# A change to a kernel

A Trainium2 kernel in Tile. Each change is traced through the code before it is run; then its result is given, and at the end why.

## The inputs

From the reference program:

~~~python
D_MODEL = 1024
BATCH = 1
SEQ = 2048
DEPTH = 1
HEAD_DIM = D_MODEL // 16
ATTN_HEADS = 6
ATTN_WIDTH = ATTN_HEADS * HEAD_DIM
ATTN_PATTERNS = ((128, 1), (512, 4), (2048, 16))
HEADS_PER_PATTERN = ATTN_HEADS // len(ATTN_PATTERNS)
CONV_GROUPS = 4
CONV_WIDTH = CONV_GROUPS * HEAD_DIM
CONV_TAPS = 31
LRU_HEADS = 6
LRU_WIDTH = LRU_HEADS * HEAD_DIM
LRU_CONV_TAPS = 4
LRU_C = 8.0
MIX_WIDTH = ATTN_WIDTH + CONV_WIDTH + LRU_WIDTH
D_FF = 4 * D_MODEL
RMS_EPS = 1e-6
LN_EPS = 1e-5
Q0 = 0
K0 = Q0 + ATTN_WIDTH
V0 = K0 + ATTN_WIDTH
CA0 = V0 + ATTN_WIDTH
CG0 = CA0 + CONV_WIDTH
LG0 = CG0 + CONV_WIDTH
LX0 = LG0 + LRU_WIDTH
IN_COLS = LX0 + LRU_WIDTH
kernel_name = "hymba_style_conv_dilattn_rglru_block"
_drawn_inputs = setup_inputs
def setup_inputs(seed: int = 0) -> dict:
    key = jax.random.key(seed)
    ks = jax.random.split(key, 20)
    n = jax.random.normal
    f32 = jnp.float32
    x = n(ks[0], (BATCH, SEQ, D_MODEL), f32)
    norm1_g = 1.0 + 0.02 * n(ks[1], (DEPTH, D_MODEL), f32)
    w_in = n(ks[2], (DEPTH, D_MODEL, IN_COLS), f32) * D_MODEL ** -0.5
    conv_dw_w = n(ks[3], (DEPTH, CONV_TAPS, CONV_WIDTH), f32) * CONV_TAPS ** -0.5
    conv_dw_b = 0.02 * n(ks[4], (DEPTH, CONV_WIDTH), f32)
    conv_ln_g = 1.0 + 0.02 * n(ks[5], (DEPTH, CONV_WIDTH), f32)
    conv_ln_b = 0.02 * n(ks[6], (DEPTH, CONV_WIDTH), f32)
    lru_conv_w = n(ks[7], (DEPTH, LRU_CONV_TAPS, LRU_WIDTH), f32) * LRU_CONV_TAPS ** -0.5
    lru_conv_b = 0.02 * n(ks[8], (DEPTH, LRU_WIDTH), f32)
    blk = LRU_WIDTH // LRU_HEADS
    lru_wa = n(ks[9], (DEPTH, LRU_HEADS, blk, blk), f32) * blk ** -0.5
    lru_ba = 0.02 * n(ks[10], (DEPTH, LRU_WIDTH), f32)
    lru_wx = n(ks[11], (DEPTH, LRU_HEADS, blk, blk), f32) * blk ** -0.5
    lru_bx = 0.02 * n(ks[12], (DEPTH, LRU_WIDTH), f32)
    a_c = jax.random.uniform(ks[13], (DEPTH, LRU_WIDTH), f32, 0.9, 0.999)
    a0 = a_c ** (1.0 / LRU_C)
    lru_lambda = jnp.log(a0) - jnp.log1p(-a0)
    w_out = n(ks[14], (DEPTH, MIX_WIDTH, D_MODEL), f32) * MIX_WIDTH ** -0.5
    norm2_g = 1.0 + 0.02 * n(ks[15], (DEPTH, D_MODEL), f32)
    w_up = n(ks[16], (DEPTH, D_MODEL, D_FF), f32) * D_MODEL ** -0.5
    w_down = n(ks[17], (DEPTH, D_FF, D_MODEL), f32) * D_FF ** -0.5
    final_g = 1.0 + 0.02 * n(ks[18], (D_MODEL,), f32)
    return {"x": x, "norm1_g": norm1_g, "w_in": w_in, "conv_dw_w": conv_dw_w, "conv_dw_b": conv_dw_b,
            "conv_ln_g": conv_ln_g, "conv_ln_b": conv_ln_b, "lru_conv_w": lru_conv_w, "lru_conv_b": lru_conv_b,
            "lru_wa": lru_wa, "lru_ba": lru_ba, "lru_wx": lru_wx, "lru_bx": lru_bx, "lru_lambda": lru_lambda,
            "w_out": w_out, "norm2_g": norm2_g, "w_up": w_up, "w_down": w_down, "final_g": final_g}
def setup_inputs(seed=0):
    import zlib
    import numpy as np
    out = dict(_drawn_inputs(seed))
    spreads = {}
    factors = {'norm1_g': 5.126,
     'conv_dw_b': 31.836,
     'conv_ln_g': 59.464,
     'conv_ln_b': 64.0,
     'lru_ba': 21.866,
     'lru_bx': 43.41,
     'norm2_g': 10.456,
     'final_g': 25.334,
     'lru_conv_b': 5.156}
    for name, (base, spread) in spreads.items():
        noise = np.random.default_rng([zlib.crc32(name.encode()), seed]).standard_normal(out[name].shape)
        drawn = base * np.exp(spread * noise) if base else spread * noise
        out[name] = __import__('jax').numpy.asarray(drawn.astype(out[name].dtype))
    for name, factor in factors.items():
        out[name] = (out[name] * factor).astype(out[name].dtype)
    return out
~~~

## The kernel

This version passes the check below. Parts that the changes do not touch are left out, as marked.

~~~python
import numpy as np
import concourse.bass as bass
import concourse.tile as tile
from concourse import mybir
F32 = mybir.dt.float32
F32R = mybir.dt.float32r
AF = mybir.ActivationFunctionType
OP = mybir.AluOpType
PSUM = bass.MemoryType.PSUM
P = 128
D = 1024
S = 2048
HS = 1024
NB = 512
KT = D // P
F = 4096
HD = 64
KH = KT // 2
TCKW = {"schedule_with_timeline_sim": False}
FT = F // P
NSET = FT // 2
MEAN = 256.0 / D
RMS_EPS = 1e-6
LN_EPS = 1e-5
TAPS = 31
LTAPS = 4
PATTERNS = ((128, 1), (512, 4), (2048, 16))
MASK = -1.0e30
LOW = -10_000_000
Q_T, K_T, V_T, CA_T, CG_T, LG_T, LX_T = 0, 3, 6, 9, 11, 13, 16
MIX_ORDER = [3, 4, 5, 6, 7, 0, 1, 2]
COLUMN_ORDER = ([11, 9, 12, 10, 0, 3, -1, 1, 4, 2, 5, 16, 13, 17, 14, 18, 15],
                [11, 9, 12, 10, 0, 3, 1, 4, 2, 5, 16, 13, 17, -1, 14, 18, 15])
VW = 3 * P
A11, A12, A22, S1, S2, S3, S4, A21 = range(8)
OUT_SHARE, UP_SHARE, DOWN_SHARE = 0.7, 1.0, 1.0
T_AT = ((2, 3), (16, 17), (8, 9), (10, 11), (12, 13), (14, 15))
S_AT = ((0, 1), (4, 5), (6, 7), (18, 19), (20, 21), (22, 23))
PRODUCTS = (1, 2, 7, 6, 4, 5, 3)
MOVING = {1: A11, 2: A12, 7: S3, 6: S2, 4: A22, 5: S1, 3: S4}
VEC = {}
# ... lines 42 to 47 left out
BX_AT = _n
VEC_N = _n + 3
CONST_N = 6 * 256 + P
def shape_constants():
# ... lines 52 to 54 left out
    j = np.arange(P)[None, :]
    for g, (window, dil) in enumerate(PATTERNS):
        if g < 2:
            prev, prev_ok = i + P - j, (i + P - j) <= window // dil
# ... lines 59 to 63 left out
        for h in range(2):
            s = slopes[2 * g + h]
            for n, (dist, ok) in enumerate(((prev, prev_ok), (own, own_ok))):
                bias = -s * (dil * dist).astype(np.float32)
                at = (2 * g + h) * 256 + n * P
# ... lines 69 to 71 left out
def body(tc, xt, w_in, w_v, w_out, w_up, w_down, vecs, lru_wa, lru_wx, consts, g_row, out, out_rows):
    nc = tc.nc
    pools = {}
    def pool(name, bufs, space=None, **kw):
        if space is not None:
            kw["space"] = space
        cm = tc.tile_pool(name=name, bufs=bufs, **kw)
        pools[name] = cm
        return cm.__enter__()
    def close(*names):
        for name in names:
            pools.pop(name).__exit__(None, None, None)
# ... lines 84 to 86 left out
    pool("edge", 1, side="right").tile([P, 8], F32, name="edge")
# ... lines 88 to 90 left out
    rounded = [(xa if i < 6 else xb).tile([P, 4 * HS], F32R, name=f"rounded{i}") for i in range(7)]
# ... lines 92 to 95 left out
    def X(i):
        return rounded[i // 4][:, i % 4 * HS:(i % 4 + 1) * HS]
    def ring(tiles):
        at = [0]
        def take():
            at[0] += 1
            return tiles[(at[0] - 1) % len(tiles)]
        return take
    slot = ring([X(i) for i in range(24)])
    wide_ring = ring([X(24 + i // 2)[:, i % 2 * NB:(i % 2 + 1) * NB] for i in range(8)])
    tmp_tile = ring([fp.tile([P, NB], F32, name=f"tmp{i}") for i in range(3)])
    raw_tile = ring([fp.tile([P, NB], F32, name=f"raw{i}") for i in range(5)])
    row_tile = ring([fp.tile([P, HS], F32, name=f"row{i}") for i in range(2)])
    def z_tile():
        return zp.tile([P, HS], F32, name="z", tag="Z")
    def wide_tile():
        return wp.tile([P, HS + 32], F32, name="wide", tag="W")
    def work(h):
        return wide_tile() if h == 0 else mtile()
    def mtile():
        return mp.tile([P, 544], F32, name="m", tag="M")
    def work_pair(h):
        if h == 0:
            t = wp.tile([P, HS + 32], F32R, name="wr", tag="W")
            return t[:, :NB], t[:, NB:HS]
        return tuple(mp.tile([P, 544], F32R, name="mr", tag="M")[:, :NB] for _ in range(2))
    taken = [0]
    def main_bank():
        taken[0] += 1
        return pm.tile([P, NB], F32, name="mm", tag="mm")
    def mix_bank():
        return px.tile([P, NB], F32, name="mb", tag="mb")
    def conv_bank():
        return pc.tile([P, NB], F32, name="cb", tag="cb")
    def low():
        return tc.high_priority(offset=LOW)
    def first():
        return tc.high_priority()
# ... lines 134 to 150 left out
    ident = cst.tile([P, P], F32, name="ident")
    ones_d = cst.tile([P, P], F32, name="ones_d")
    ones_cr = cst.tile([P, P], F32R, name="ones_cr")
    vec = cst.tile([P, VEC_N], F32, name="vec")
# ... lines 155 to 160 left out
    nc.vector.tensor_copy(warm[:, :NB].rearrange("p (j n) -> p j n", j=4), fill.unsqueeze(1).to_broadcast([P, 4, P]))
    warm_bank = conv_bank()
    for _ in range(9):
        nc.tensor.matmul(warm_bank, warm[:, :P], warm[:, :NB], start=True, stop=True)
    eps_r = cst.tile([P, 1], F32, name="eps_r")
    nc.gpsimd.memset(eps_r, RMS_EPS)
    eps_l = cst.tile([P, 1], F32, name="eps_l")
    nc.gpsimd.memset(eps_l, LN_EPS)
    rcol = [cst.tile([P, HS // P], F32, name=f"rcol{h}") for h in range(2)]
    root = cst.tile([P, 16], F32, name="root")
    first_sums = root[:, 8:12]
    splus = cst.tile([P, 16], F32, name="splus")
    stat = [cst.tile([P, 96], F32, name=f"stat{h}") for h in range(2)]
    ncol = [cst.tile([P, 48], F32, name=f"ncol{h}") for h in range(2)]
    def v(name, i=0, n=1):
        at = VEC[name][0] + i
        return vec[:, at:at + n]
    def setup():
        raw = wide_tile()[:, :3 * P]
        for m, w in enumerate((lru_wa, lru_wx)):
            for j in range(2):
                at = (m + j) % 2 * HD
# ... lines 183 to 185 left out
        split(raw, gh, gl)
        for part, a in enumerate((gh, gl)):
            nc.sync.dma_start(gates_w.rearrange("t p n -> p t n")[:, :, part * P:(part + 1) * P],
                              a.bitcast(F32).rearrange("p (t n) -> p t n", t=3))
        zero = cst.tile([P, 32], F32, name="zero")
# ... lines 191 to 213 left out
        for i in nc.cur_bb.bb.instructions[mark:]:
            if i.engine in late:
                tc.add_manual_dep(i, late[i.engine].name, mybir.DependencyInfo(
                    mybir.DependencyClass.NoSync, mybir.DependencyReason.DATA), reason="late")
    def split(raw, h, l, scale=None):
        if scale is None:
            nc.scalar.copy(h, raw)
            nc.vector.tensor_sub(l, raw, h.bitcast(F32))
        else:
            nc.scalar.activation(h, raw, AF.Copy, scale=scale)
            nc.vector.scalar_tensor_tensor(l, raw, scale, h.bitcast(F32), op0=OP.mult, op1=OP.subtract)
    def load_w(src, rest=None):
# ... lines 226 to 228 left out
        if rest is None:
            nc.sync.dma_start(raw, src)
            split(raw, h, l)
            return h, l
        def part(c, cast):
            nc.sync.dma_start(raw[:, c], src[:, c])
            cast(h[:, c], raw[:, c])
            nc.vector.tensor_sub(l[:, c], raw[:, c], h[:, c].bitcast(F32))
        part(slice(0, P), nc.vector.tensor_copy)
        rest.append(lambda: part(slice(P, n), nc.scalar.copy))
        return h, l
    def products(banks, w, n, a, first_, last_):
        wh, wl = w
        ah, al = a
        sl = slice(n * P, (n + 1) * P)
        for b, bank in enumerate(banks):
            cols = slice(b * NB, (b + 1) * NB)
            nc.tensor.matmul(bank, wh[:, sl], ah[:, cols], start=first_, stop=False)
        for b, bank in enumerate(banks):
            cols = slice(b * NB, (b + 1) * NB)
            nc.tensor.matmul(bank, wh[:, sl], al[:, cols], start=False, stop=False)
        for b, bank in enumerate(banks):
            cols = slice(b * NB, (b + 1) * NB)
            nc.tensor.matmul(bank, wl[:, sl], ah[:, cols], start=False, stop=last_)
    def sum_squares(sq, k, blk, src):
        cols = slice(blk * NB, (blk + 1) * NB)
        if k == 0:
            nc.scalar.activation(sq[:, cols], src, AF.Square)
        else:
            t = tmp_tile()
            if last_square[0] is None or k < 3:
                last_square[0] = nc.scalar.activation(t, src, AF.Square)
            else:
                nc.scalar.activation(t, src, AF.Square)
            nc.vector.tensor_add(sq[:, cols], sq[:, cols], t)
    def total(bank, ones, pair):
        h, l = pair
        with first():
            nc.tensor.matmul(bank, ones, h, start=True, stop=False)
            nc.tensor.matmul(bank, ones, l, start=False, stop=True)
    def quarter_mean(bank, pair):
        nc.tensor.matmul(bank, ones_cr, pair[0], start=True, stop=False)
        nc.tensor.matmul(bank, ones_cr, pair[1], start=False, stop=True)
# ... lines 272 to 284 left out
    def project(src, group, acts, nk, evac, hook=None):
        banks = [[main_bank() if i < 2 else mix_bank() for _ in range(2)] for i in range(len(group))]
        w = {}
        rest = None if len(acts) else []
        if not len(acts):
            acts.between = lambda: w.update({i: load_w(src(t, 0), rest) for i, t in enumerate(group)})
        for k in range(nk):
            while len(acts) < k + 1:
# ... lines 293 to 295 left out
            if rest and not k:
                for b in range(2):
                    cols = slice(b * NB, (b + 1) * NB)
                    for x, y in ((0, 0), (0, 1), (1, 0)):
                        for i in range(len(group)):
                            nc.tensor.matmul(banks[i][b], w[i][x][:, :P], acts[0][y][:, cols], start=x + y == 0, stop=False)
            for i, t in enumerate(group if k or rest is None else ()):
                if k % 4 == 0 and (k or i not in w):
                    w[i] = load_w(src(t, k // 4), None if k else rest)
# ... lines 305 to 309 left out
            while len(acts) < (min(k + 2, nk) if k < 4 else nk):
                acts.more()
        for i, t in enumerate(group):
            evac(t, banks[i])
    last_x = [None]
    late = {}
    last_square = [None]
    def inproj(h, after=None):
        sq = row_tile()
        class Acts(list):
            between = None
            def more(self):
# ... lines 322 to 345 left out
        def norm():
            for blk in range(2):
                cols = slice(blk * NB, (blk + 1) * NB)
                pair = [X((8 if h else 16) + i)[:, cols] for i in range(2)]
                split(sq[:, cols], *pair)
                bank = main_bank() if h else (mix_bank, conv_bank)[blk]()
                with first():
                    quarter_mean(bank, pair)
                    nc.scalar.activation(r1[:, cols], bank, AF.Sqrt, bias=eps_r, scale=MEAN)
                    nc.vector.reciprocal(r1[:, cols], r1[:, cols])
# ... lines 356 to 358 left out
        def evac(t, banks):
            z = z_tile()
            for b, bank in enumerate(banks):
                cols = slice(b * NB, (b + 1) * NB)
                r = r1[:, cols]
# ... lines 364 to 397 left out
        def project_v():
            if h == 0:
                with tc.issue_after(last_x[0].ins):
                    nc.sync.dma_start(ident, consts[:, 6 * 256:])
            nc.sync.dma_start(rscr[tok].rearrange("(a n) -> a n", a=1), r1[0:1, :])
            rows = raw_tile()[0:8, 0:P]
            nc.sync.dma_start(rows, rscr[tok].rearrange("(c p) -> c p", p=P))
            bank = (main_bank if h else conv_bank)()
            nc.tensor.transpose(bank[:, 0:HS // P], rows, ident[0:8, 0:8])
            nc.scalar.copy(rcol[h], bank[:, :HS // P])
            for c0 in range(0, HS // P, 4):
                banks = [main_bank()[:, :VW] for _ in range(4)]
                loaded = {}
                for k, part in [(k, half) for half in ((0, 1), (2, 3)) for k in range(2)] + [(k, range(4)) for k in range(2, KT)]:
                    if k not in loaded:
                        loaded[k] = load_w(w_v[k])
                    wh, wl = loaded[k]
                    ah, al = acts[k]
                    for i in part:
                        bank = banks[i]
                        c = slice((c0 + i) * P, (c0 + i + 1) * P)
                        nc.tensor.matmul(bank, ah[:, c], wh, start=k == 0, stop=False)
                        nc.tensor.matmul(bank, ah[:, c], wl, start=False, stop=False)
                        nc.tensor.matmul(bank, al[:, c], wh, start=False, stop=k == KT - 1)
                for i, bank in enumerate(banks):
                    c = c0 + i
                    if i % 2 == 0:
# ... lines 425 to 427 left out
                    nc.sync.dma_start(vscr[h * HS + c * P:h * HS + (c + 1) * P, :], o)
        for n, grp in enumerate(cols_):
            if grp[0] < 0:
                project_v()
# ... lines 432 to 439 left out
    def loads(h):
        return nc.gpsimd if h else nc.sync
    def stores(h):
        return nc.gpsimd if h else nc.sync
    def after_all(ins, earlier):
        for i in earlier:
            tc.add_manual_dep(ins, i.name, mybir.DependencyInfo(
                mybir.DependencyClass.NoSync, mybir.DependencyReason.DATA), reason="after")
    def conv_taps(t0, n, early, tiles=(0, 1)):
        tile_, q = wide_tile if early else mtile, nc.sync if early else nc.gpsimd
# ... lines 450 to 456 left out
        for k in range(TAPS):
            for t, u, a in zip(tiles, us, ys):
                w = v("conv_dw_w", t * TAPS + k)
                if k == 0:
# ... lines 461 to 466 left out
    def conv_norm(t0, yc, early):
# ... lines 468 to 475 left out
        yield 0
        bank = conv_bank()
        mark = len(nc.cur_bb.bb.instructions)
        total(bank, ones_cr, pair)
        if early:
            after_all(nc.cur_bb.bb.instructions[mark], ready)
        yield 0
        for a in yc:
# ... lines 484 to 494 left out
        yield 0
        bank = conv_bank()
        mark = len(nc.cur_bb.bb.instructions)
        total(bank, ones_cr, pair)
        if early:
            after_all(nc.cur_bb.bb.instructions[mark], ready)
        yield 0
        nc.scalar.activation(s, bank, AF.Sqrt, bias=eps_l)
        nc.vector.reciprocal(s, s)
        yield 3.3
        for t, a in enumerate(yc):
            nc.vector.tensor_mul(a, a, s)
            nc.scalar.activation(a, a, AF.Silu, scale=v("conv_ln_g", t), bias=v("conv_ln_b", t))
        yield 1.4
        for t, a in enumerate(yc):
            q.dma_start(mscr[3 + t][:, t0:t0 + NB], a)
        yield 0
    def conv_whole(t0, n, early):
        ys = yield from conv_taps(t0, n, early)
        for c in range(0, n, NB):
            yield from conv_norm(t0 + c, [a[:, c:c + NB] for a in ys], early)
    def conv_ahead(t0):
        a, = yield from conv_taps(t0, HS, True, (0,))
        nc.sync.dma_start(cscr, a)
    def conv_rest(t0):
        for c in range(0, HS, NB):
            other = mtile()[:, :NB]
            nc.gpsimd.dma_start(other, cscr[:, c:c + NB])
            a, = yield from conv_taps(t0 + c, NB, False, (1,))
            yield from conv_norm(t0 + c, [other, a], False)
    state = cst.tile([P, 3], F32, name="state")
    rows_asked = []
    def mtile_r():
        return mp.tile([P, 544], F32R, name="mr", tag="M")[:, :NB]
    def lru_mixer(h):
        n = HS if h == 0 else NB
        early, sigmoids = {}, []
        if h == 0:
            early = dict(enumerate(work_pair(h)))
            for t in early:
                loads(h).dma_start(early[t][:, :2 * P].bitcast(F32), gates_w[t])
        for t0 in range(h * HS, (h + 1) * HS, n):
            for t in range(3):
                x = work(h)
                if t in early:
                    gw = early[t]
                else:
                    gw = mtile_r()
                asked = loads(h).dma_start(x[:, :n + 3], lscr[t][:, t0 + 29:t0 + n + 32])
                if h == 0:
                    rows_asked.append(asked.ins)
                if t not in early:
                    loads(h).dma_start(gw[:, :2 * P].bitcast(F32), gates_w[t])
                u = work(h)[:, :n]
                if h:
                    yield 0
                    yield 0
                nc.vector.tensor_scalar(u, x[:, 0:n], v("lru_conv_w", t * LTAPS), v("lru_conv_b", t), op0=OP.mult, op1=OP.add)
                for k in range(1, LTAPS):
                    if k == 2:
                        yield 1.3
                    nc.vector.scalar_tensor_tensor(u, x[:, k:k + n], v("lru_conv_w", t * LTAPS + k), u, op0=OP.mult, op1=OP.add)
                yield 1.5
                r, i = work(h)[:, :n], work(h)[:, :n]
                split_, readies = [], []
                for c in range(0, n, NB):
                    mark = len(nc.cur_bb.bb.instructions)
                    split_.append(work_pair(h))
                    split(u[:, c:c + NB], *split_[-1])
                    readies.append(nc.cur_bb.bb.instructions[mark:])
                    yield 0.7
                    yield 0
                for c, (uh, ul) in zip(range(0, n, NB), split_):
                    gate_banks = conv_bank(), mix_bank()
                    heads = slice(0, HD), slice(HD, P)
                    with first():
                        for part, (y, to) in enumerate(((uh, 0), (ul, 0), (uh, 1))):
                            for j, (bank, jp) in enumerate(zip(gate_banks, heads)):
                                gate = nc.tensor.matmul(bank, gw[jp, to * P:(to + 1) * P], y[jp], start=part == 0, stop=part == 2)
                                if h == 0 and part + j:
                                    after_all(gate.ins, [last_gate])
                                last_gate = gate.ins
                                if h == 0 and part + j == 0:
                                    after_all(gate.ins, readies[c // NB] + sigmoids[-1:])
                    for j, (bank, jp) in enumerate(zip(gate_banks, heads)):
                        other = heads[1 - j]
                        nc.scalar.activation(r[jp, c:c + NB], bank[jp], AF.Sigmoid, bias=v("lru_ba", t)[jp])
                        nc.scalar.activation(i[jp, c:c + NB], bank[other], AF.Sigmoid, bias=vec[other, BX_AT + t:BX_AT + t + 1])
                        sigmoids.append(nc.cur_bb.bb.instructions[-1])
                    yield 0
                nc.vector.tensor_mul(u, u, i)
                gg = work(h)[:, :n]
                loads(h).dma_start(gg, gscr[t][:, t0:t0 + n])
                a = work(h)[:, :n]
                nc.scalar.activation(a, r, AF.Exp, scale=splus[:, 12 + t:13 + t])
                nc.scalar.activation(r, r, AF.Tanh, scale=splus[:, 9 + t:10 + t])
                yield 0.7
                nc.scalar.activation(i, a, AF.Square)
                nc.vector.scalar_tensor_tensor(r, i, 1.0, r, op0=OP.add, op1=OP.mult)
                nc.scalar.activation(r, r, AF.Sqrt)
                yield 0.7
                nc.vector.tensor_mul(u, u, r)
                init = 0.0 if t0 == 0 else state[:, t:t + 1]
                nc.vector.tensor_tensor_scan(i, a, u, init, OP.mult, OP.add)
                if t0 + n < S:
                    nc.vector.tensor_copy(state[:, t:t + 1], i[:, n - 1:n])
                yield 2.1
                nc.vector.tensor_mul(gg, gg, i)
                yield 0.7
                stores(h).dma_start(mscr[5 + t][:, t0:t0 + n], gg)
    def attn_loads(h):
        return nc.gpsimd
    def fetch_keys(h, g, bt, half):
        load = attn_loads(h).dma_start
        c0 = h * HS + bt * NB + half * 256
        back = (P, NB, HS)[g]
        own = slice(c0, c0 + 256)
        lead = 0 if c0 < back else P if g == 0 else 256
        width = lead + 256
        raw = mtile()[:, :NB]
        for a in range(2):
            ap = slice(a * HD, (a + 1) * HD)
            load(raw[ap, :].rearrange("p (j n) -> p j n", j=2), zscr[Q_T + g][:, own].rearrange("(j p) n -> p j n", j=2))
        lows = []
        for j in range(2 if lead else 1):
            kl = mtile_r()[:, :width if lead else NB]
            lows.append(kl)
            rows = slice(j * HD, (j + 1) * HD)
            for a in range(2):
# ... lines 624 to 650 left out
    def split_keys(raw, lows, vv, lead):
        qs = mtile_r()
        nc.scalar.copy(qs, raw)
        nc.vector.tensor_sub(qs[HD:, :], raw[HD:, :], qs[HD:, :].bitcast(F32))
        keys = []
        for kl in lows:
            kh = mtile_r()[:, :kl.shape[-1]]
            nc.scalar.copy(kh, kl.bitcast(F32))
            nc.vector.tensor_sub(kl, kl.bitcast(F32), kh.bitcast(F32))
            keys += [(kh, kl)] if lead else [(kh[:, j * 256:(j + 1) * 256], kl[:, j * 256:(j + 1) * 256]) for j in range(2)]
        return qs, keys, vv, lead
    def behind(ins, main):
        tc.add_manual_dep(ins, main.name, mybir.DependencyInfo(
            mybir.DependencyClass.Sync, mybir.DependencyReason.DATA), reason="pace")
    def mixers(h):
        if h:
            yield from attention(h)
            yield from combine(h)
            yield from conv_rest(HS)
            yield from lru_mixer(h)
        else:
            yield from attention(0)
            yield from conv_whole(0, HS, True)
            yield from lru_mixer(0)
            yield from combine(0)
    aside, chores, credit = [None], [], [0.0]
    def chore():
        if chores and next(chores[0], chores) is chores:
            chores.pop(0)
    mains, seen, settled = {}, [0], {}
    held_engines = (mybir.EngineType.PE, mybir.EngineType.DVE, mybir.EngineType.Activation)
    def attention(h):
        queued = []
        def chain(i):
            if queued:
                tc.add_manual_dep(i.ins, queued[-1].name, mybir.DependencyInfo(
                    mybir.DependencyClass.NoSync, mybir.DependencyReason.DATA), reason="chain")
            queued.append(i.ins)
        sets = [(g, bt, half) for g in range(3) for bt in range(2) for half in range(2)]
        t0 = h * HS
        def bias_of(g):
            b = mtile()[:, :NB]
            attn_loads(h).dma_start(b, consts[:, g * NB:(g + 1) * NB])
            return b
        bias = bias_of(0)
        if h == 0:
            behind(nc.cur_bb.bb.instructions[-1], last_square[0].ins)
        got = fetch_keys(h, *sets[0])
        yield 0
# ... lines 700 to 724 left out
        def run_done():
            if done:
                for f in done.pop(0):
                    f()
        def values():
            nonlocal ob
            if turned[0][2] == 0:
                ob = mix_bank()
            for g, bt, u, prev, before, own, p, vv in reversed(turned):
                sl = slice(u * P, (u + 1) * P)
                for at in ((0, before), (P, own)):
# ... lines 736 to 744 left out
            if u == 3:
                batch_end(g, bt, ob)
        for n, (g, bt, half) in enumerate(sets):
            for uu in range(2):
                u = half * 2 + uu
# ... lines 750 to 757 left out
                neg = ncol[h][:, 2 * unit:2 * unit + 2]
                s = conv_bank() if h else mix_bank()
                sb = mtile()[:, :NB]
                lo = 0 if prev else P
                for j in range(2):
                    sc = s[:, j * 256:(j + 1) * 256]
                    with first():
                        for i, kk in enumerate(keys[j]):
                            if prev and g:
                                kk = kk.rearrange("p (b n) -> p b n", b=2)[:, :, uu * P:(uu + 1) * P]
# ... lines 768 to 788 left out
                def turn(g=g, bt=bt, u=u, prev=prev, before=before, own=own, sb=sb, vv=vv):
                    pt = mix_bank()
                    with first():
                        for i in range(4):
                            if i % 2 or prev:
                                chain(nc.tensor.transpose(pt[:, i * P:(i + 1) * P], sb[:, i * P:(i + 1) * P], ident))
                    if prev:
                        nc.scalar.copy(sb, pt)
                    else:
                        for j in range(2):
                            nc.scalar.copy(sb[:, j * 256 + P:j * 256 + 256], pt[:, j * 256 + P:j * 256 + 256])
                    turned.append((g, bt, u, prev, before, own, sb, vv))
# ... lines 801 to 812 left out
    def store_stats(h, g):
        st = stat[h][:, 32 * g:32 * (g + 1)]
        dst = sscr[g][h * HS:(h + 1) * HS]
        if g == 0:
            stores(h).dma_start(dst.rearrange("(u p) f -> p u f", p=P), st.rearrange("p (u f) -> p u f", f=4))
        elif g == 1:
            stores(h).dma_start(dst.rearrange("(b s r) f -> s b r f", b=2, r=4), st.rearrange("p (b r f) -> p b r f", b=2, r=4))
        else:
            for e in range(2):
                stores(h).dma_start(dst.rearrange("(s u e) f -> e s u f", u=8, e=2)[e],
                                    st[e * HD:(e + 1) * HD].rearrange("p (u f) -> p u f", f=4))
    def combine(h):
# ... lines 825 to 836 left out
        for j in range(2):
            jp = slice(j * HD, (j + 1) * HD)
            nc.vector.tensor_copy(m[jp], both[jp, :, :, j])
            nc.vector.tensor_copy(l[jp], both[jp, :, :, 2 + j])
        def wide(a):
            return a.unsqueeze(1).to_broadcast([P, 3, 16])
# ... lines 843 to 853 left out
        for g in range(3):
            for j in range(2):
                sent = stores(h).dma_start(wscr[g][j, t0:t0 + HS].rearrange("(c w) -> c w", w=16), m[j * HD:(j + 1) * HD, g, :])
                if h == 0:
                    after_all(sent.ins, rows_asked)
        yield 0
        parts = [(b, g) for b in range(2) for g in range(3)]
        held = []
        def scale():
            c, g, w, o = held.pop(0)
            nc.vector.tensor_mul(o, o, w)
            return c, g, o
        for b, g in parts:
# ... lines 867 to 871 left out
            if h:
                for i in asked:
                    behind(i.ins, mains[mybir.EngineType.DVE])
            held.append((c, g, w, o))
            yield 0
# ... lines 877 to 885 left out
    def tick(share):
# ... lines 887 to 893 left out
        at = len(traced)
        cost = next(aside[0], None)
        for i in traced[at:]:
            if i.engine in held_engines and i.engine in mains:
                tc.add_manual_dep(i, mains[i.engine].name, mybir.DependencyInfo(
                    mybir.DependencyClass.NoSync, mybir.DependencyReason.DATA), reason="step")
        seen[0] = len(traced)
        if cost is None:
# ... lines 902 to 904 left out
    def hi(i):
        return X(i)[:, :NB]
    def lo(i):
        return X(i)[:, NB:]
    def f32(a):
        return a.bitcast(F32)
    def halves(raw, h, l):
        nc.scalar.copy(h, raw)
        nc.vector.tensor_sub(l, raw, f32(h))
    OPS = {A11: (0, 1, 8, 9), S2: (2, 24, 10, 11), S3: (3, 25, 12, 13), S1: (4, 5, 14, 15), A12: (6, 26, 16, 17),
           S4: (7, 27, 18, 19), A22: (20, 21, 22, 23)}
    ACTS = (16, 8)
    CHANNELS = (0, 4, 1, 5, 2, 6, 3, 7)
    def out_at(n):
        return 1 - n // 4 % 2, n % 4 + n // 8 * 4
    def act_load(h, m, n0, n1):
        i, t0 = ACTS[m] + n0, h * HS + m * NB
        k = MIX_ORDER[n0]
        dst = rounded[i // 4].rearrange("p (s b n) -> p s b n", s=4, b=2)[:, i % 4:i % 4 + n1 - n0, 1, :]
        nc.sync.dma_start(f32(dst), mscr[k:k + n1 - n0, :, t0:t0 + NB].rearrange("k p n -> p k n"))
    def act_split(m, n):
        i = ACTS[m] + n
        halves(f32(lo(i)), hi(i), lo(i))
    def out_pair(w, pairs):
        if w in (2, 3):
            return X(20 + 2 * w), X(21 + 2 * w)
        i = w % 4 * 2
        return pairs[i:i + 2]
    plain_w = {}
    def out_load(w, tile_):
        plain_w[w] = tile_
        nc.sync.dma_start(tile_, w_out[CHANNELS[w]])
    def out_split(w, pairs):
        wh, wl = out_pair(w, pairs)
        halves(plain_w.pop(w), wh, wl)
    def out_matmuls(n, pairs, banks, ks):
        m, w = out_at(n)
        wh, wl = out_pair(w, pairs)
        bank = banks[n % 4]
        b0 = ACTS[m]
        for k in ks:
            sl = slice(k * P, (k + 1) * P)
            nc.tensor.matmul(bank, wh[:, sl], hi(b0 + k), start=k == 0, stop=False)
            nc.tensor.matmul(bank, wh[:, sl], lo(b0 + k), start=False, stop=False)
            nc.tensor.matmul(bank, wl[:, sl], hi(b0 + k), start=False, stop=k == KT - 1)
    def out_first(pairs, tiles):
        out_load(0, tiles[0])
        out_load(1, tiles[1])
        for n0, n1 in ((0, 2), (2, 4), (4, 5), (5, 8)):
            act_load(0, 1, n0, n1)
        last_act = next(i for i in reversed(nc.cur_bb.bb.instructions) if i.engine == mybir.EngineType.Activation)
        with tc.issue_after(last_act):
            out_split(0, pairs)
            for n in range(KT):
                act_split(1, n)
            out_split(1, pairs)
    def out_second(h, tiles):
        out_load(2, tiles[0])
        out_load(3, tiles[1])
        for n0, n1 in ((0, 2), (2, 4), (4, 5), (5, 8)):
            act_load(h, 0, n0, n1)
    def low_tiles(h):
        lp = pool(f"low{h}", 1, side="right", reuse_waits="tile")
        wraw = lp.tile([P, 4 * NB], F32, name="wraw")
        more = [lp.tile([P, HS], F32R, name=f"pair{5 + i}") for i in range(3)]
        plain = lp.tile([P, 3 * NB], F32, name="low")
        twos = [lp.tile([P, HS], F32, name=f"two{i}") for i in range(5)]
        ones = [lp.tile([P, NB], F32, name=f"low{i}") for i in range(3)]
        both = [t[:, i * NB:(i + 1) * NB] for t in twos for i in range(2)]
        at = [wraw[:, i * NB:(i + 1) * NB] for i in range(4)] + [plain[:, i * NB:(i + 1) * NB] for i in range(3)]
        return wraw, plain, at + ones[:1] + both[:4] + ones[1:] + both[4:], more, twos
    class Weights:
        def __init__(self, wraw, plain, at, pairs):
            self.wraw, self.plain, self.at, self.pairs = wraw, plain, at, pairs
        def load(self, f):
            at = self.at
            nc.sync.dma_start(at[2], w_up[f][:, 2 * NB:3 * NB])
            nc.sync.dma_start(at[0], w_up[f][:, 0:NB])
            nc.sync.dma_start(at[4 + f % 2 * 2], w_up[f][:, NB:2 * NB])
        def sums(self, f):
            at, b22 = self.at, self.at[4 + f % 2 * 2]
            nc.vector.tensor_sub(at[3], at[2], at[0])
            nc.vector.tensor_sub(at[2], b22, at[2])
            nc.vector.tensor_sub(at[1], b22, at[3])
        def first(self):
            halves(self.wraw[:, :HS], self.pairs[0], self.pairs[1])
        def second(self):
            halves(self.wraw[:, HS:], self.pairs[2], self.pairs[3])
        def load_plain(self, f):
            nc.sync.dma_start(self.at[5], w_up[f][:, 3 * NB:])
        def before_fourth(self):
            nc.vector.tensor_sub(self.at[7], self.at[5], self.at[1])
        def plain_(self, f):
            halves(self.plain[:, f % 2 * NB:f % 2 * NB + HS], self.pairs[4], self.pairs[5])
        def fourth(self):
            halves(self.at[7], self.pairs[6][:, :NB], self.pairs[6][:, NB:])
        def of(self, i, f):
            if i == 4:
                return self.pairs[6][:, :NB], self.pairs[6][:, NB:]
            n, c = {1: (0, 0), 6: (0, 1), 7: (2, 0), 5: (2, 1)}.get(i, (4, (i + f + 1) % 2))
            return [self.pairs[n + j][:, c * NB:(c + 1) * NB] for j in range(2)]
    def sp_order():
        queued, mark = [], [len(nc.cur_bb.bb.instructions)]
        def in_order():
            for i in nc.cur_bb.bb.instructions[mark[0]:]:
                if i.engine == mybir.EngineType.SP:
                    if queued:
                        tc.add_manual_dep(i, queued[-1].name, mybir.DependencyInfo(
                            mybir.DependencyClass.NoSync, mybir.DependencyReason.DATA), reason="queue")
                    queued.append(i)
            mark[0] = len(nc.cur_bb.bb.instructions)
        return in_order
    def outproj(h, wts, banks, begun, twos):
        at, pairs = wts.at, wts.pairs
# ... lines 1019 to 1021 left out
        names = (A21, A22, S1, A11, A12)
        tiles = [dict(zip(names, [at[i] for i in where])) for where in (
            (0, 1, 2, 3, 4), (17 if h else 5, 6, 7, 13, 15), (11, 5, 9, 7, 13), (10, 8, 3, 15, 17))]
        def where(n):
            m, w = out_at(n)
            return m, CHANNELS[w], slice(h * HS + m * NB, h * HS + (m + 1) * NB)
        def residual(n):
            m, d, tok = where(n)
            nc.sync.dma_start(e_at[n % es], xt[d][:, tok])
# ... lines 1031 to 1065 left out
        for n in range(16):
# ... lines 1067 to 1073 left out
            if 1 <= n < 4:
# ... lines 1075 to 1077 left out
                for i in nc.cur_bb.bb.instructions[mark:]:
                    if i.engine in settled:
                        tc.add_manual_dep(i, settled[i.engine].name, mybir.DependencyInfo(
                            mybir.DependencyClass.NoSync, mybir.DependencyReason.DATA), reason="settled")
            if n == 12:
                for k in (2, 3):
# ... lines 1084 to 1104 left out
    def split_op(op, k, src):
        halves(src, hi(OPS[op][k]), lo(OPS[op][k]))
    def up(h, wts, banks, rest, prologue):
        sq, tiles = rest
        at = wts.at
        a_, b, d_ = banks[0], banks[1], banks[2:4]
        tile_ = ring(at[8:14])
        OF = {1: A11, 2: A12, 3: S4, 4: A22, 5: S1, 6: S2, 7: S3}
        def product(i, f, bank, fresh):
            wh, wl = wts.of(i, f)
            for k in range(KH):
                x = OPS[OF[i]][k]
                sl = slice(k * P, (k + 1) * P)
                kw = {} if fresh else {"skip_group_check": True}
                nc.tensor.matmul(bank, wh[:, sl], hi(x), start=fresh and k == 0, stop=False, **kw)
                nc.tensor.matmul(bank, wh[:, sl], lo(x), start=False, stop=False, **kw)
                nc.tensor.matmul(bank, wl[:, sl], hi(x), start=False, stop=k == KH - 1, **kw)
        def put(q, f, t):
            nc.sync.dma_start(fscr[h, q, f], t)
        def squared(t, src):
            with first():
                nc.scalar.activation(t, src, AF.Relu)
            nc.scalar.activation(t, t, AF.Square)
# ... lines 1128 to 1143 left out
        for f in range(NSET + 1):
            last = f == NSET - 1
            def extra(stage):
                if not f:
                    start_of(stage)
                elif last:
                    prologue(stage)
            if f < NSET:
                d = d_[f % 2]
                product(1, f, a_, True)
                with first():
                    nc.scalar.copy(b, a_)
                if not last:
                    wts.load(f + 1)
                extra(0)
# ... lines 1159 to 1189 left out
            for op, o, x, y, q in sums[2:]:
                op(o, x, y)
            if f and not last:
                wts.sums(f + 1)
                wts.first()
# ... lines 1195 to 1209 left out
            if not f:
                for m in range(2):
                    bank = conv_bank()
                    quarter_mean(bank, means[m])
                    nc.scalar.activation(sq[m], bank, AF.Identity, bias=eps_r, scale=MEAN)
                    nc.scalar.dma_start(nscr[h:h + 1, m * NB:(m + 1) * NB], sq[m][0:1, :])
            elif not last:
                wts.second()
            extra(3)
# ... lines 1219 to 1223 left out
            if not f:
                wts.sums(1)
                wts.first()
            if not last:
                wts.load_plain(f + 1)
            extra(4)
# ... lines 1230 to 1236 left out
            extra(5)
            if not last:
                wts.plain_(f + 1)
                wts.before_fourth()
# ... lines 1241 to 1246 left out
        def t_tiles(t):
            return [X(i) for i in T_AT[t % 6]]
        def s_tiles(g):
            return [X(i) for i in S_AT[g % 6]]
        def two(a):
            return a.rearrange("p (k n) -> p k n", k=2)
        def s_load(g):
            n, kp = divmod(g, 8)
            nc.sync.dma_start(two(f32(s_tiles(g)[1])),
                              fscr[h, MOVING[PRODUCTS[n]], 2 * kp:2 * kp + 2].rearrange("k p n -> p k n"))
        def s_split(g):
            sh, sl = s_tiles(g)
            halves(f32(sl), sh, sl)
        def t_load(t):
            n, kp = divmod(t, 8)
            i = PRODUCTS[n]
            def block(dst, a, b):
                rows = slice(16 * a + 2 * kp, 16 * a + 2 * kp + 2)
                nc.sync.dma_start(two(dst), w_down[rows, :, b * NB:(b + 1) * NB].rearrange("k p n -> p k n"))
            if i == 1:
                block(plain_t[t] if t in plain_t else second[t % 3], 0, 0)
            if i in (2, 7, 5):
                block(kept[kp], *{2: (1, 0), 7: (1, 1), 5: (0, 1)}[i])
            if i in (7, 6, 4, 5, 3):
                block(second[t % 3], *{7: (0, 1), 6: (0, 0), 4: (1, 0), 5: (0, 0), 3: (1, 1)}[i])
        def t_sum(t):
            n, kp = divmod(t, 8)
            i = PRODUCTS[n]
            if i in (7, 5):
                nc.vector.tensor_sub(kept[kp], kept[kp], second[t % 3])
            elif i == 6:
                nc.vector.tensor_add(kept[kp], kept[kp], second[t % 3])
            elif i == 4:
                nc.vector.tensor_sub(kept[kp], second[t % 3], kept[kp])
        def t_split(t):
            n, kp = divmod(t, 8)
            th, tl = t_tiles(t)
            halves(plain_t[t] if t in plain_t else second[t % 3] if n == 0 or PRODUCTS[n] == 3 else kept[kp], th, tl)
# ... lines 1285 to 1313 left out
    def down(h, steps, banks, hooks):
        s_load, s_split, s_tiles, t_load, t_sum, t_split, t_tiles, kept, second = steps
        lp = pool(f"early{h}", 1, reuse_waits="tile")
        kept.extend(lp.tile([P, HS], F32, name=f"kept{i}") for i in range(8))
        u = lp.tile([P, 4 * NB], F32, name="u")
        sp = pool(f"second{h}", 1, side="right", reuse_waits="tile")
        second.extend(sp.tile([P, HS], F32, name=f"second{i}") for i in range(3))
        rp = pool(f"late{h}", 1, side="right", reuse_waits="tile")
        mrow = rp.tile([P, HS], F32, name="mrow")
        z1, vv, z0 = (rp.tile([P, 4 * NB], F32, name=n) for n in ("z1", "v", "z0"))
        sq = {m: rp.tile([P, NB], F32, name=f"sum{m}") for m in (1, 0)}
        if h:
            g_rows, u_sq = (mtile()[:, :NB] for _ in range(2))
        tmps = [rp.tile([P, NB], F32, name=f"square{i}") for i in range(2)]
        def part(t, j):
            return t[:, j * NB:(j + 1) * NB]
        def tok(m):
            return slice(h * HS + m * NB, h * HS + (m + 1) * NB)
        def three(t):
            return t.rearrange("p (j n) -> p j n", j=4)
        def res_load(z, m, dh):
            nc.sync.dma_start(three(z), xscr[4 * dh:4 * dh + 4, :, tok(m)].rearrange("j p n -> p j n"))
        def res_scale(z, m):
            nc.vector.tensor_mul(three(z), three(z), mrow[:, m * NB:(m + 1) * NB].unsqueeze(1).to_broadcast([P, 4, NB]))
        def squares(m, z, fresh):
            for j in range(4):
                if fresh and j == 0:
                    nc.scalar.activation(sq[m], part(z, j), AF.Square)
                else:
                    t = tmps[j % 2]
                    nc.scalar.activation(t, part(z, j), AF.Square)
                    nc.vector.tensor_add(sq[m], sq[m], t)
                if j % 2:
                    yield
        def finish(m, zs, load=None):
# ... lines 1349 to 1351 left out
            for j in range(4):
                q = tmps[(j + 1) % 2]
                nc.scalar.activation(q, part(zs[-1], j), AF.Square)
                nc.vector.tensor_add(r, r, q)
                if j % 2:
# ... lines 1357 to 1359 left out
            yield
            bank = conv_bank()
            quarter_mean(bank, pair)
            if load is not None:
# ... lines 1364 to 1370 left out
        def scaled(m, zs):
            r = sq[m]
            for dh in (1, 0):
                for j in range(4):
                    d = 4 * dh + j
                    y = part(zs[dh], j)
                    nc.vector.scalar_tensor_tensor(y, y, v("final_g", d), r, op0=OP.mult, op1=OP.mult)
                    if j % 2:
                        yield
                        for q in (j - 1, j):
                            nc.gpsimd.dma_start(out[4 * dh + q][:, tok(m)], part(zs[dh], q))
        def turn(bank, z, c):
            for j in range(4):
                nc.tensor.transpose(bank[:, j * P:(j + 1) * P], z[:, j * NB + c * P:j * NB + (c + 1) * P], ident)
        kept_rows, begun_rows = [], []
        def last_aside(kp, x):
# ... lines 1387 to 1392 left out
            if (kp, x) in ((2, 1), (2, 3), (2, 7), (3, 5)):
                bank = mix_bank()
                turn(bank, vv, len(begun_rows))
                begun_rows.append(mtile()[:, :NB])
# ... lines 1397 to 1400 left out
            if kp == 1 and x % 2:
                j = x // 2
                nc.scalar.activation(part(u, j), part(u, j), AF.Copy, scale=v("final_g", j))
            elif (kp, x) == (3, 7):
                sums = conv_bank()
                for c in range(4):
                    nc.tensor.matmul(sums[:, c:c + 1], r[:, c * P:(c + 1) * P], ones_d[:, 0:1], start=True, stop=True)
                nc.scalar.copy(first_sums, sums[:, :4])
            elif kp in (4, 5, 6) and x == 4 or (kp, x) == (6, 7):
                c = len(kept_rows)
                kept_rows.append(mix_bank() if c < 3 else conv_bank())
                turn(kept_rows[c], u, c)
        def rows_done(c):
# ... lines 1414 to 1428 left out
        def ahead(g):
            mark = len(nc.cur_bb.bb.instructions)
            ahead_(g)
            if copied_out and g % 8 < 2:
                for i in nc.cur_bb.bb.instructions[mark:]:
                    if i.engine == mybir.EngineType.Activation and "DMA" not in type(i).__name__.upper():
                        after_all(i, copied_out[1:2])
            elif g % 8 == 2:
                copied_out.clear()
        def ahead_(g):
            for name, to, do in (("s load", 6, s_load), ("s split", 3, s_split), ("sum", 4, t_sum), ("split", 3, t_split), ("load", 6, t_load)):
                while upto[name] < min(g + to, 56):
                    do(upto[name])
                    upto[name] += 1
# ... lines 1443 to 1458 left out
        def evac(i, j):
            if i == 1:
                nc.scalar.copy(part(u, j), banks[j])
            elif i == 7:
                copied_out.append(nc.scalar.copy(part(vv, j), banks[j]).ins)
            elif i == 6:
                nc.vector.tensor_add(part(u, j), part(u, j), banks[j])
            else:
                z = {2: z0, 4: z1, 5: z0, 3: vv}[i]
                nc.vector.tensor_add(part(z, j), part(z, j), banks[j])
                if h and i == 5:
                    nc.vector.tensor_add(part(vv, j), part(vv, j), banks[j])
# ... lines 1471 to 1536 left out
        def again():
            nc.gpsimd.dma_start(three(z1), yscr[:, :, tok(0)].rearrange("j p n -> p j n"))
        return finish(0, (z1, vv), again)
    def run(gen):
        for _ in gen:
            pass
# ... lines 1543 to 1545 left out
    with tc.high_priority(offset=-1500):
        run(mixers(0))
    def left_pairs(h):
        bp = pool(f"pairs{h}", 1, reuse_waits="tile")
        return [bp.tile([P, HS], F32R, name=f"pair{i}") for i in range(5)]
    pairs = []
    def between(n):
        if n == 4:
            with tc.high_priority(offset=-1000):
                run(conv_ahead(HS))
        elif n == len(COLUMN_ORDER[1]) - 2:
            close("wide")
            pairs.extend(left_pairs(0))
            stage = pool("stage", 1, reuse_waits="tile")
            out_first(pairs, [stage.tile([P, HS], F32, name=f"stage{i}") for i in range(2)])
# ... lines 1561 to 1566 left out
    banks = [main.tile([P, NB], F32, name=f"bank{i}") for i in range(4)]
    banks = banks[taken[0] % 4:] + banks[:taken[0] % 4]
    begun = 0
    for h in range(2):
        wraw, plain, at, more, twos = low_tiles(h)
# ... lines 1572 to 1578 left out
        def hooks(kp):
# ... lines 1580 to 1582 left out
            elif h == 0 and kp == 1:
                close("early0")
                nb = pool("xb1", 1, reuse_waits="tile")
                rounded[6] = nb.tile([P, 4 * HS], F32R, name="rounded7")
# ... lines 1587 to 1625 left out
_LAUNCH = (("xt", (KT, P, S)), ("w_in", (16, P, KT * P)), ("w_v", (KT, P, VW)), ("w_out", (KT, P, KT * P)), ("w_up", (NSET, P, 4 * NB)),
           ("w_down", (FT, P, D)), ("vecs", (P, VEC_N)), ("lru_wa", (6, HD, HD)), ("lru_wx", (6, HD, HD)),
           ("consts", (P, CONST_N)), ("g_row", (1, NB)))
def kernel(**inputs):
# ... lines 1630 to 1632 left out
    def lhs(w, m):
        return w.reshape(KT, P, m, P).transpose(2, 1, 0, 3).reshape(m, P, KT * P)
    def chan(x):
        return x.reshape(-1, x.shape[-1] // P, P).transpose(2, 1, 0).reshape(P, -1)
# ... lines 1637 to 1652 left out
    args = [nc.dram_tensor(f"in_{n}", shape, F32, kind="ExternalInput").ap() for n, shape in _LAUNCH]
    out = nc.dram_tensor("out", (KT, P, S), F32, kind="ExternalOutput").ap()
    out_rows = nc.dram_tensor("out_rows", (NB // P, P, D), F32, kind="ExternalOutput").ap()
# ... lines 1656 to 1662 left out
~~~

## The check

Each version is built for the chip and then run in the instruction-level simulator with its race detector on. The run must end, and the outputs must be finite and agree with the reference within bounds. A version can fail by a data race, a semaphore race, a deadlock, NaN or inf, wrong values, a read of memory that it has not written, or a refusal by the build. The simulator fills memory that was never written with NaN and refuses most reads of bytes that still belong to an earlier tile. Tile gives a tile its slot at its first write; tiles of one tag take their slots in the order in which the code first writes them, while other ready work may be reordered; a deadlock over slots is found when the kernel is built. The race detector takes semaphore waits and drains, with what follows from them, as order. Queue order serves between TensorE's matmuls and transposes, except in the row-tile case below; on another engine it does not order a compute instruction's write after an earlier compute instruction's read, whatever the distance. It also counts as data races, when nothing orders them, two engines on one PSUM bank and 32-partition quadrant, reads included; two matmuls from different row tiles of one tiling mode into one bank and quadrant; and two Pool instructions in which different Q7 cores both read or both write the same 16 partitions, the cores being counted from each operand's start partition. A wait on an engine's compute instruction covers its earlier compute instructions. Most reads of SBUF or PSUM bytes last written under another tensor's name are refused, padding included.

## Change 1, to the kernel above

~~~diff
--- before.py
+++ after.py
@@ -565,11 +565,11 @@
                     yield 0.7
                     yield 0
                 for c, (uh, ul) in zip(range(0, n, NB), split_):
-                    gate_banks = conv_bank(), mix_bank()
+                    gate_banks = conv_bank(), mix_bank() if h else conv_bank()
                     heads = slice(0, HD), slice(HD, P)
                     with first():
                         for part, (y, to) in enumerate(((uh, 0), (ul, 0), (uh, 1))):
-                            for j, (bank, jp) in enumerate(zip(gate_banks, heads)):
+                            for j, (bank, jp) in enumerate(reversed(list(zip(gate_banks, heads)))):
                                 gate = nc.tensor.matmul(bank, gw[jp, to * P:(to + 1) * P], y[jp], start=part == 0, stop=part == 2)
                                 if h == 0 and part + j:
                                     after_all(gate.ins, [last_gate])
~~~

### Trace

1. The diff.
 - Hunk line 1: in `lru_mixer`, for h == 0 `gate_banks` becomes two tiles of tag "cb" (pool `pc`) instead of one "cb" and one "mb" (pool `px`). For h == 1 the conditional still yields `conv_bank(), mix_bank()`.
 - Hunk line 2: the matmul loop over `zip(gate_banks, heads)` runs backwards, so j == 0 is the pair (second bank, partitions 64..127) and j == 1 is (first bank, partitions 0..63).
 - No shape, SBUF tag or DRAM index changes.

2. Reversal: does a bank get the wrong head? Each pair stays together: gate_banks[1] goes with HD..P for both `gw[jp, ...]` and `y[jp]`. The sigmoid loop still uses the forward `zip(gate_banks, heads)` and reads `bank[jp]` and `bank[other]`. So gate_banks[0] still holds the head-0 products. Values are unchanged; closed.

3. Reversal: accumulation flags. `start=part == 0, stop=part == 2` depend only on part. Each bank sees hi·hi (start), lo·hi, hi·lo (stop), in order. The banks are separate tiles, and each takes matmuls of one row half only. Two row tiles into one bank would be a race, but the two open groups never share a live bank. Closed.

4. Reversal: the manual chain in h == 0. Trip part 0, j 0 writes gate_banks[1] and depends on `readies[c // NB] + sigmoids[-1:]`. Every later gate has `after_all(gate.ins, [last_gate])`. With B = gate_banks[1] and A = gate_banks[0], the PE order is fixed as B0, A0, B1, A1, B2, A2. The chain itself has no cycle, since `sigmoids[-1:]` belongs to the previous chunk, and the first chunk of the first trip has an empty list.

5. Reversal in h == 1. The mix tile is written first and the conv tile second, one tile of each tag per chunk. Order within each tag is unchanged, and each waits only on its own earlier tile. Nothing closes on itself here.

6. Question: has tag "cb" two slots? The pool lines for `pm`, `px` and `pc` are left out, so the count must come from printed uses. PSUM has 8 banks of 2 KiB per partition, as the Trainium skill's PSUM page states, and each [P, NB] F32 tile fills one. `pm` takes four: `banks[taken[0] % 4:]` rotates over four, and `project_v` holds four main banks at once. Four remain for `px` and `pc`.

7. Splitting the four. `kept_rows.append(mix_bank() if c < 3 else conv_bank())` keeps turns of u at (4,4), (5,4), (6,4) from mix and the fourth, (6,7), from conv, in one list indexed later by row. That points to three mix slots and one conv slot. In `attention(0)`, `ob = mix_bank()` lives across a batch while `s = mix_bank()` and `pt = mix_bank()` serve each unit: three mix users again. Every printed use of `conv_bank` takes one at a time: `conv_norm` takes its second after the first's work, the mean loop in `up` takes one per m, and `norm` takes `(mix_bank, conv_bank)[blk]`, one of each. The old `gate_banks` likewise takes one of each. This fits 3 + 1; a 2 + 2 split is not excluded by a printed pool line.

8. With one "cb" slot, first trip of h == 0 (t0 = 0, t = 0, c = 0). B0 is the first write of B and takes the slot once the earlier conv tile is released. A0 is the first write of A and needs that same slot, so it waits for B's release. B's release follows its last accessors: B1, B2 and the two sigmoid reads of B. B1 carries `after_all(gate.ins, [last_gate])`, where last_gate is A0. So A0 waits for B's release, B's release waits for B1, and B1 waits for A0. That is a cycle.

9. Could the scheduler escape by reordering? The NoSync edges pin B1 behind A0, and A0 cannot be given another slot. The condition `if h == 0 and part + j` applies exactly in the changed half. The forward order would close the same cycle with A and B exchanged, so the reversal neither causes nor cures it.

10. If the slots were two, both banks would be live together, the sigmoids would free them and the next chunk would wait on those reads. Nothing else in the hunk would then fail: operands remain SBUF to PSUM, and ScalarE reading PSUM is legal.

11. Weighing. Values, flags and row tiles hold. The deciding matter is the conv pool's size, unseen but inferred as one from eight banks less four main and three mix. On that count the slot cycle A0 → release of B → B1 → A0 exists on every schedule and is met while the kernel is built, ahead of any simulation. The forecast is a deadlock over the "cb" slot, with the remaining doubt lying in the unseen pool line.

Verdict before the run: it deadlocks (chance of passing: 11 in 100).

### Result

The version deadlocked.

~~~text
DeadlockException: Deadlock detected!
Tile cb_2400 (needed by I-2403, InstMatmult from kernel.py::573) is waiting for a slot of tag 'cb' (without tag= or offset=, a tile's tag is its name) of pool 'pconv' (bufs=1); all of that tag's slots are held by cb_2401.
If the tiles on a line above must be live at the same time, raise bufs= for their tag or give some of them another tag.
  line 1656, in kernel: with tile.TileContext(nc, **TCKW) as tc:
~~~

## Trying a fix

Step 8 found it: `cb_2400` is A, `cb_2401` is B, I-2403 is A0 at line 573, and pool `pconv` has bufs=1. A repair must let B be read out before A0; one bank for both heads would mix row tiles.

~~~diff
--- before.py
+++ after.py
@@ -566,9 +566,9 @@
                     yield 0
                 for c, (uh, ul) in zip(range(0, n, NB), split_):
-                    gate_banks = conv_bank(), mix_bank() if h else conv_bank()
                     heads = slice(0, HD), slice(HD, P)
-                    with first():
-                        for part, (y, to) in enumerate(((uh, 0), (ul, 0), (uh, 1))):
-                            for j, (bank, jp) in enumerate(reversed(list(zip(gate_banks, heads)))):
+                    for j, jp in enumerate(reversed(heads)):
+                        bank = conv_bank() if h == 0 or j else mix_bank()
+                        with first():
+                            for part, (y, to) in enumerate(((uh, 0), (ul, 0), (uh, 1))):
                                 gate = nc.tensor.matmul(bank, gw[jp, to * P:(to + 1) * P], y[jp], start=part == 0, stop=part == 2)
                                 if h == 0 and part + j:
@@ -577,6 +577,5 @@
                                 if h == 0 and part + j == 0:
                                     after_all(gate.ins, readies[c // NB] + sigmoids[-1:])
-                    for j, (bank, jp) in enumerate(zip(gate_banks, heads)):
-                        other = heads[1 - j]
+                        other = heads[j]
                         nc.scalar.activation(r[jp, c:c + NB], bank[jp], AF.Sigmoid, bias=v("lru_ba", t)[jp])
                         nc.scalar.activation(i[jp, c:c + NB], bank[other], AF.Sigmoid, bias=vec[other, BX_AT + t:BX_AT + t + 1])
~~~

Each head now finishes its three matmuls and both sigmoid reads before the next bank is first written, so one `cb` slot serves twice and every wait points backward. Row tiles are parted by those reads. `heads[j]` is the opposite half under the reversed walk, so values hold. The risk is an unseen ordering edge on ScalarE or another `cb` user, since the second head now waits for sigmoids; it looks small. Chance of passing: 86 in 100.

The patched version passed the check.

The pass confirms that one `cb` slot serves both heads when each head's matmuls and sigmoids are finished in turn; the patched version was not run on a chip. It cures the fault and, for `h == 0`, keeps a `cb` tile for each head and the reversed order. A repair need not have B read out before A0: as the message says, another tag for one tile would also part them, and another tag is what the code before the change had. For `h == 1` the heads use different tags, so there no slot wait holds the second head until the first head's sigmoids are done, and the row tiles are parted by their banks. It gives up alternating the two heads' matmuls, for h == 1 as well, where the `mb` and `cb` banks did not compete. No run tested the reversal alone.

## Why change 1 failed

Tiles that share one slot cannot be live together: the holder's last use must not depend on the next tile's first write. A tag's slot count comes from its bufs, here the pool's (bufs=1). The dependence came from `after_all(gate.ins, [last_gate])`, which for h == 0 kept the two banks' matmuls alternating. Before the change the second bank was an `mb` tile, so the same chain never made the two banks compete for a slot.

On a chip. The build stops while the instructions are being ordered, so no program exists and nothing reaches a chip.

The trace in hindsight. Step 8 decided the case and holds, and so does step 9's point that the forward order would close the same cycle. Steps 6 and 7 rested on the left-out pool line and inferred one conv slot from eight banks less four main and three mix; the message confirms the one conv slot, which settles the doubt left open in step 11. The mix count of three stays an inference that no message shows. The patched version passed with the chain still in place and each head's matmuls grouped, so no second fault showed.

To carry over. When a change moves a tile to another tag, count that tag's slots against the tiles live together, and check whether any dependence, through data or a manual ordering edge, makes a use of the tile that holds the slot wait for the first write of the tile that needs it.
